# A change to a kernel

A Trainium2 kernel in raw Bass. Each change is traced through the code before it is run; then its result is given, and at the end why.

## The inputs

From the reference program:

~~~python
D_MODEL = 1024
BATCH = 1
SEQ = 512
DEPTH = 1
D_PLE = 256
RWKV_WIDTH = D_MODEL // 2
RWKV_HEAD = 64
RWKV_HEADS = RWKV_WIDTH // RWKV_HEAD
DECAY_LORA = 64
AAA_LORA = 64
GATE_LORA = 128
GN_EPS = RWKV_HEAD * 1e-5
DIFF_WIDTH = D_MODEL // 2
DIFF_HEADS = 4
DIFF_HEAD_DIM = DIFF_WIDTH // DIFF_HEADS // 2
SUBLN_EPS = 1e-5
Q_BLOCK = 128
D_FF = 4 * D_MODEL
NORM_EPS = 1e-6
RWKV_COLS = 3 * RWKV_WIDTH + DECAY_LORA + AAA_LORA + GATE_LORA
ATTN_COLS = 3 * DIFF_WIDTH
GATE_COLS = 2 * D_MODEL
IN_COLS = RWKV_COLS + ATTN_COLS + GATE_COLS
PLE_DIM = 256
EPS = 1e-6
GLA_HEADS = 4
GLA_DK = D_MODEL // 2 // GLA_HEADS
GLA_DV = D_MODEL // GLA_HEADS
GLA_RANK = 16
GLA_TAU = 16.0
GLA_CHUNK = 64
GLA_QK_W = GLA_HEADS * GLA_DK
GLA_V_W = GLA_HEADS * GLA_DV
ATT_GROUPS = ((128, 1), (512, 4), (2048, 16))
ATT_HEADS_PER_GROUP = 4
ATT_HEAD_DIM = 128
N_ATT_GROUPS = len(ATT_GROUPS)
N_ATT_HEADS = N_ATT_GROUPS * ATT_HEADS_PER_GROUP
ATT_W = ATT_HEADS_PER_GROUP * ATT_HEAD_DIM
def setup_inputs(seed=0):
    out = dict(first_inputs(seed))
    for name, value in second_inputs(seed + 1).items():
        if name != "x":
            out[name + "_2"] = value
    return out
def setup_inputs(seed=0):
    import zlib
    import numpy as np
    out = dict(_drawn_inputs(seed))
    spreads = {}
    factors = {'rwkv_w2': 8.0,
     'rwkv_a0': 3.804,
     'rwkv_a2': 4.272,
     'rwkv_k_k': 6.357,
     'rwkv_k_a': 3.326,
     'rwkv_lnx_w': 3.485,
     'rwkv_lnx_b': 8.0,
     'lam_k1': 2.745,
     'lam_k2': 4.305,
     'norm_ple_g': 7.851,
     'ln1_2': 4.016,
     'b_a_2': 3.345,
     'gla_gn_2': 22.068,
     'ln2_2': 12.078,
     'ln3_2': 200.0,
     'ln_f_2': 22.675,
     'p_2': 8.0,
     'w_pp_2': 8.0,
     'w_pg_2': 8.0,
     'rel_bias_2': 6.071}
    for name, (base, spread) in spreads.items():
        noise = np.random.default_rng([zlib.crc32(name.encode()), seed]).standard_normal(out[name].shape)
        drawn = base * np.exp(spread * noise) if base else spread * noise
        out[name] = jnp.asarray(drawn.astype(out[name].dtype))
    for name, factor in factors.items():
        out[name] = (out[name] * factor).astype(out[name].dtype)
    return out
~~~

## The kernel

This version passes the check below. Parts that the changes do not touch are left out, as marked.

~~~python
import math
from contextlib import ExitStack
import numpy as np
import concourse.bass as bass
from concourse import mybir
F32 = mybir.dt.float32
F32R = mybir.dt.float32r
ALU = mybir.AluOpType
ACT = mybir.ActivationFunctionType
AX_X = mybir.AxisListType.X
P = 128
SEQ = 512
TT = SEQ // P
D = 1024
DT = D // P
RW = 512
RT = RW // P
NH = 8
HN = 64
CH = 64
NC = SEQ // CH
# ... lines 22 to 45 left out
NWORK = 49
# ... lines 47 to 59 left out
for _name, _n in (("ident", P), ("upper_diag", P), ("head_ones", P), ("ones", P), ("ident64", HN),
                  ("before", CH), ("upto", CH), ("pair", CH), ("low", CH * len(LEVELS))):
# ... lines 62 to 114 left out
def both(*name):
    return [(*name, g) for g in range(2)]
def chunk_jobs():
    j = [("tr", 3, 0)] + both("LQ", 0)
    for t in range(TT):
        s = t - 1
        j += both("T0", t) + (both("w", s) if t else []) + both("X", t, 1)
        j += both("MQ", t) + ([] if t else [("tr", 0, 0)])
        for n in range(1, LAST):
            j += both("T", t, n) + beside(t, n) + both("X", t, n + 1) + [("TT", t, n)] + behind(t, n)
        j += both("TT", t, LAST)
    t = TT - 1
    j += [SLICED] + both("w", t) + [MIDGATE] + both("gh", t) + both("rr", t) + both("yl", t)
    return j + [("st", 2 * t)] + [("lg", m) for m in range(RT)] + [("yf", t)]
def beside(t, n):
# ... lines 130 to 144 stand in the diff
    return range(2 * t, 2 * t + (2 if t < TT - 1 else 1))
def value_jobs():
    return [("v2", g, e, t) for g in VALUE_GROUPS for e in range(2) for t in range(TT)]
def head_jobs(h):
# ... lines 149 to 152 left out
        jobs = head_jobs(h + 1) if h < 3 else [("gg", i) for i in range(6)]
# ... lines 154 to 222 left out
def two_blocks(nc, stream, xT, pT, p2T, vecs, cons, dist, w2a2, g2, wa2, relc, reltab, scratch, spill, rows):
# ... lines 224 to 226 left out
    for job in order:
        assert job not in place or job == SLICED
# ... lines 229 to 242 left out
    for job in order:
# ... lines 244 to 247 left out
    with ctx:
# ... lines 249 to 260 left out
        work = at_tile("work", 0, [P, NWORK, SEQ])
# ... lines 262 to 282 left out
        bank_drained = [sem(f"bank_drained{b}") for b in range(BANKS)]
# ... lines 284 to 286 left out
        dve_step = sem("dve_step")
        def bank(job):
            return psum[place[job][0]]
        def nth(*job):
            return place[job][0]
        def computed(*job):
            b, use = place[job]
            return bank_full[b], use + 1
        def is_drained(*job):
            b, use = place[job]
            return bank_drained[b], use + 1
        def blocks_to(*job):
            return min(begun[job] + RING, BS["end"])
# ... lines 300 to 302 left out
        def C(name, i=0):
            a, n = CON[name]
            return con[:, a + i * P:a + i * P + min(n, P)]
# ... lines 306 to 308 left out
        def W(i):
            return work[:, i, :] if i < NWORK else hf[:, i - NWORK, :]
# ... lines 311 to 319 left out
        pc = sb("pc", [P, RT, NC])
        ends = sb("ends", [P, RT, NC])
        ident = C("ident")
        R0, K0, V0, A0, KK0, SIG0, CUM0, BO0 = 0, 4, 8, 12, 16, 20, 24, 28
# ... lines 324 to 331 left out
        YL = 10
        ONES = C("ones")
        def tok(q, t):
            return W({0: 36, 1: 38, 2: 35, 3: 39 + t}[q])
# ... lines 336 to 338 left out
        def grp(tile):
            return tile.rearrange("p (m n) -> p m n", m=4)
# ... lines 341 to 348 left out
        QB, QK = [parts(W(45)), parts(W(43))], [parts(W(46)), parts(nr[:, 1, :])]
        WG = [grp(W(8)), grp(W(9))]
# ... lines 351 to 399 left out
        def _(sp):
# ... lines 401 to 420 left out
            for b in range(TT):
                for q in range(2):
                    sp.wait_ge(*is_drained("fin", b, q))
                    sp.dma_start(rows[b * P:(b + 1) * P, q * SEQ:(q + 1) * SEQ], W(ROWS + 2 * b + q)).then_inc(sem("stored"), 16)
            sp.wait_ge(sem("stored"), 16 * DT)
        @block.gpsimd
        def _(pool):
            pool.wait_ge(sem("x_in3"), 16)
            pool.dma_start(con[:, :], cons).then_inc(sem("con_in"), 16)
            pool.dma_start(work[:, 16, :], dist).then_inc(sem("dist_in"), 16)
# ... lines 431 to 438 left out
            pool.dma_start(work[0:33, 32:35, 0:RELW], relc).then_inc(sem("relc_in"), 16)
            pool.wait_ge(*is_drained("wo", 1, DT - 1))
            pool.dma_start(work[:, 35:37, :], pT.rearrange("(k p) t -> p k t", p=P)).then_inc(sem("p_in"), 16)
            for m in range(RT):
                pool.dma_start(g2_sb[32 * m:32 * m + 16, m * P:(m + 1) * P], wa2[:, m * P:(m + 1) * P]).then_inc(sem("wa2_in"), 16)
            for g in range(3):
                pool.wait_ge(*is_drained("rel", g))
                pool.dma_start(scratch[4 * g:4 * g + 4, 0:RELW], work[4 * g:4 * g + 4, 40 + g, 0:RELW]).then_inc(sem("rel_rows"), 16)
            pool.wait_ge(sem("rel_rows"), 16 * 3)
            for g in range(3):
                copies = (P if g == 0 else 40) - 1
                pool.dma_start(scratch[4 * g:4 * g + 4, RELW:RELW + copies * RELW].rearrange("c (p n) -> c p n", n=RELW),
                               scratch[4 * g:4 * g + 4, 0:RELW].unsqueeze(1).broadcast_to([4, copies, RELW])).then_inc(sem("rel_out"), 16)
# ... lines 452 to 477 left out
            pool.dma_start(work[:, 35:37, :], p2T.rearrange("(k p) t -> p k t", p=P)).then_inc(sem("p2_in"), 16)
            pool.wait_ge(sem("p2_in"), 16)
        @block.tensor
        def _(pe):
            state = {"next": 0, "release": 0, "used": 0}
            def take(*job):
                assert order[state["next"]] == job, (order[state["next"]], job)
                state["next"] += 1
                b, use = place[job]
                if use:
                    pe.wait_ge(bank_drained[b], use)
                return psum[b]
# ... lines 490 to 492 left out
                pe.wait_ge(sem("split_lo"), index + 1)
# ... lines 494 to 572 left out
            def project_together(jobs, hi, lo, hi_ready, lo_ready):
                outs = [take(*job) for job in jobs]
# ... lines 575 to 591 left out
            def single(job, pairs, cols=SEQ, parts=P):
                for i, (out, lhsT, rhs, start, stop) in enumerate(pairs):
                    ins = mm(out, lhsT, rhs, start, stop, i == len(pairs) - 1)
                ins.then_inc(bank_full[nth(*job)], 1)
# ... lines 596 to 688 left out
            def turn_tile(q, t):
                out = take("tr", q, t)
                for m in range(RT):
                    ins = pe.transpose(out[:, m * P:(m + 1) * P],
                                       work[:, FEAT[q] + m, t * P:(t + 1) * P], ident)
                ins.then_inc(bank_full[nth("tr", q, t)], 1)
# ... lines 695 to 708 left out
            def rows(k):
                return slice(64 * k, 64 * k + 64)
            def cell(q0, g, m, c):
                return work[rows(g), q0 + m, c * CH:(c + 1) * CH]
            def head(tile, m, g):
                return tile[:, (2 * m + g) * HN:(2 * m + g + 1) * HN]
            def side_by_side(jobs, steps):
                end = {which: n for n, (which, *_) in enumerate(steps)}
                for n, (which, out, lhsT, rhs, start, stop) in enumerate(steps):
                    ins = mm(out, lhsT, rhs, start, stop, n == end[which])
                    if n == end[which]:
                        ins.then_inc(bank_full[nth(*jobs[which])], 1)
            CORNERS = ((0, 0), (1, 1), (0, 1), (1, 0))
            DIAGONAL = ((0, 0), (1, 1)), ((1, 0), (0, 1))
            def both_products(name, t, lq):
                jobs = both(name, t)
                outs = [take(*job) for job in jobs]
                side_by_side(jobs, [(g, outs[g][rows(c), m * P:(m + 1) * P], cell(lq, g, m, 2 * t + c),
                                     work[rows(g), R0 + m:KK0 + m + 1:KK0 - R0, (2 * t + c) * CH:(2 * t + c + 1) * CH],
                                     True, True) for m in range(4) for g, c in CORNERS])
            def times(jobs, left, right):
                outs = [take(*job) for job in jobs]
                side_by_side(jobs, [(g, outs[g][rows(c), m * CH:(m + 1) * CH], left(g, m)[rows(c), :],
                                     right(g, m)[rows(c), :], True, True)
                                    for phase in DIAGONAL for m in range(4) for c, g in phase])
            def first_inverse(t):
                pe.wait_ge(sem("lower"), 2 * t + 2)
                times(both("T0", t), lambda g, m: LTB[t % 2][:, g, m, :], lambda g, m: C("ident64"))
            def off_diagonal(t, n):
# ... lines 738 to 740 left out
                if n == 1:
                    times(both("X", t, n), lambda g, m: lower_t[:, g, m, :], lambda g, m: TB[:, g, m, :])
                    return
                jobs = both("X", t, n)
                outs = [take(*job) for job in jobs]
                side_by_side(jobs, [(c, outs[c][rows(g), m * CH:(m + 1) * CH], lower_t[rows(c), g, m, :],
                                     TB[rows(c), g, m, :], True, True) for m in range(4) for c, g in CORNERS])
            def wider(t, n):
                for g in range(2):
                    pe.wait_ge(*is_drained("X", t, n, g))
                if n == 1:
                    pe.wait_ge(sem("TT0"), t + 1)
                    turned = TTB[t % 2]
                    times(both("T", t, n), lambda g, m: turned[:, g, m, :], lambda g, m: XB[:, g, m, :])
# ... lines 755 to 757 left out
                jobs = both("T" if n < LAST else "TT", t, n)
                outs = [take(*job) for job in jobs]
                left, right = (turned, XB) if n < LAST else (XB, turned)
                side_by_side(jobs, [(g, outs[g][rows(c), m * CH:(m + 1) * CH], left[rows(g), c, m, :],
                                     right[rows(g), c, m, :], True, True) for m in range(4) for g, c in CORNERS])
# ... lines 763 to 769 left out
            def masked_values(t):
                for g in range(2):
                    pe.wait_ge(*is_drained("MQ", t, g))
                pe.wait_ge(*is_drained("tr", 3, t))
                times(both("mv", t), lambda g, m: MB[:, g, m, :], lambda g, m: head(tok(3, t), m, g))
            def solved(t):
                pe.wait_ge(*is_drained("tr", 0, t))
                for g in range(2):
                    pe.wait_ge(*is_drained("mv", t, g))
                    pe.wait_ge(*is_drained("TT", t, LAST, g))
                jobs = both("w", t)
                outs = [grp(take(*job)[:, :]) for job in jobs]
                turned = TTB[t % 2]
                steps = []
                for phase in DIAGONAL:
                    for m in range(4):
                        n = slice((2 * m) * HN, (2 * m + 1) * HN), slice((2 * m + 1) * HN, (2 * m + 2) * HN)
# ... lines 787 to 808 stand in the diff
                    pe.wait_ge(*is_drained("MQ", t, g))
                jobs = both("rr", t)
# ... lines 811 to 825 stand in the diff
                    pe.wait_ge(sem("state"), c - 1)
                out = take("st", c)
                single(("st", c), [(out[rows(g), m * HN:(m + 1) * HN], cell(KK0, g, m, c),
                                    cell(state_at(c)[0], g, m, state_at(c)[1]), True, True)
                                   for m in range(4) for g in range(2)])
            def from_states(t):
                for c in range(2):
                    pe.wait_ge(*is_drained("rr", t, c))
                    pe.wait_ge(*is_drained("gh", t, c))
                if t:
                    pe.wait_ge(sem("state"), 2 * t)
                out = take("yf", t)
                single(("yf", t), [(out[rows(g), m * P + CH * c:m * P + CH * (c + 1)],
                                    cell(state_at(2 * t + c)[0], g, m, state_at(2 * t + c)[1]),
                                    cell(R0, g, m, 2 * t + c), True, True)
                                   for m in range(4) for c in range(0 if t else 1, 2) for g in range(2)])
            turn_tile(3, 0)
            both_products("LQ", 0, A0)
            slices(7)
            first_inverse(0)
            for t in range(TT):
# ... lines 847 to 851 left out
                off_diagonal(t, 1)
                both_products("MQ", t, K0)
                if t == 0:
# ... lines 855 to 875 stand in the diff
                off_diagonal(t, 3)
                turned_wider(t, 2)
# ... lines 878 to 889 stand in the diff
                turned_wider(t, 3)
                if t < TT - 1:
# ... lines 892 to 903 stand in the diff
                wider(t, 5)
                if t < TT - 1:
                    first_inverse(t + 1)
            assert order[state["next"]] == SLICED and passes["done"] == 24
# ... lines 908 to 916 stand in the diff
            for m in range(RT):
                out = take("lg", m)
                single(("lg", m), [(out[:, :], g2_sb[:, m * P:(m + 1) * P], SGD, True, True)])
            from_states(TT - 1)
            for hh in range(4):
                pe.wait_ge(sem("sq_sub"), hh + 1)
                out = take("sl", hh)
                single(("sl", hh), [(out[:, :], ONES, W(TMP + hh), True, True)])
            for m in range(RT):
                pe.wait_ge(*is_drained("yf", TT - 1))
                out = take("mu", m)
                single(("mu", m), [(out[:, :], C("head_ones"), W(Y0 + m), True, True)])
# ... lines 929 to 931 left out
            for m in range(RT):
                pe.wait_ge(sem("sq_y"), m + 1)
                out = take("va", m)
                single(("va", m), [(out[:, :], C("head_ones"), W(TMP + m), True, True)])
# ... lines 936 to 944 left out
            def rel(g):
                out = take("rel", g)
                single(("rel", g), [(out[0:12, 0:RELW], tab[0:33, 0:12], work[0:33, 32 + g, 0:RELW], True, True)])
# ... lines 948 to 1015 left out
            for m in range(RT):
                r = slice(32 * m, 32 * m + 16)
                out = take("z", m)
                single(("z", m), [(out[:, :], g2_sb[r, m * P:(m + 1) * P], work[r, HA, :], True, True)])
            pe.wait_ge(sem("factor"), 1)
            out = take("rt")
            single(("rt",), [(out[:, t:t + 1], factor[:, t * P:(t + 1) * P], ident[:, 0:1], True, True) for t in range(TT)])
# ... lines 1023 to 1032 left out
            for t in range(TT):
                out = take("kt", t)
                for m in range(4):
                    ins = pe.transpose(out[:, m * P:(m + 1) * P], work[:, HK0 + m, t * P:(t + 1) * P], ident)
# ... lines 1037 to 1043 left out
            for t in range(TT):
# ... lines 1045 to 1052 left out
                for hh in range(2):
                    jobs = [("up", c, hh) for c in chunks_of(t)]
                    outs = [take(*job) for job in jobs]
# ... lines 1056 to 1158 left out
        def _(act):
# ... lines 1160 to 1164 left out
            def tick():
                count["step"] += 1
                return 1
# ... lines 1168 to 1227 left out
            f(work[0:64, TANH, :], work[0:64, WDAD, :], ACT.Tanh).then_inc(sem("tanh"), 1)
# ... lines 1229 to 1235 left out
            for m in range(RT):
# ... lines 1237 to 1241 left out
                f(W(A0 + m), bank(("la", m))[:, :], ACT.Sigmoid, bias=V("rwkv_a0", m)).then_inc(bank_drained[nth("la", m)], 1)
# ... lines 1243 to 1262 left out
                act.wait_ge(sem("before"), m + 1)
# ... lines 1264 to 1286 left out
            def copy_out1(i, hh, b):
                split_hi(blocks_to("o", hh, b))
                act.wait_ge(*computed("o", hh, b))
                f(work[:, OB[hh], b * P:(b + 1) * P], bank(("o", hh, b))[:, 0:P], ACT.Copy).then_inc(bank_drained[nth("o", hh, b)], 1)
# ... lines 1291 to 1305 left out
            def copy_tile(q, t):
                split_hi(blocks_to("tr", q, t))
                act.wait_ge(*computed("tr", q, t))
                f(tok(q, t), bank(("tr", q, t))[:, :], ACT.Copy).then_inc(bank_drained[nth("tr", q, t)], 1)
            def copy_half(dst, *job):
                split_hi(blocks_to(*job))
                act.wait_ge(*computed(*job))
                f(dst, bank(job)[:, 0:4 * CH].rearrange("p (m n) -> p m n", m=4), ACT.Copy).then_inc(bank_drained[nth(*job)], 1)
            def copy_wider(t, n):
                for g in range(2):
                    copy_half(TB[:, g, :, :], "T", t, n, g)
# ... lines 1317 to 1321 left out
            def copy_last(t):
                for g in range(2):
                    copy_half(TTB[t % 2][:, g, :, :], "TT", t, LAST, g)
            def copy_values(t):
                for g in range(2):
                    copy_half(MVB[:, g, :, :], "mv", t, g)
            def copy_solved(t):
                for g in range(2):
# ... lines 1330 to 1341 stand in the diff
                f(gate_home(job), gate_home(job), ACT.Sigmoid).then_inc(sem("gates"), 1)
            def square_sub(hh):
                act.wait_ge(*is_drained("o", hh, TT - 1))
# ... lines 1345 to 1349 left out
            copy_tile(3, 0)
            for t in range(TT):
# ... lines 1352 to 1354 left out
                else:
                    copy_tile(0, 0)
                copy_wider(t, 1)
                if t == 0:
# ... lines 1359 to 1384 stand in the diff
                    for i in range(4 * t, min(4 * t + 4, len(GATE_STEPS))):
                        open_gate(i)
                    if t == 1:
                        split_hi(weight_block(SLICED) + RING)
                    if t == 0:
                        act.wait_ge(*computed(*SLICED))
                        f(gate_home(SLICED), bank(SLICED)[:, :], ACT.Sigmoid).then_inc(bank_drained[nth(*SLICED)], 1)
                else:
# ... lines 1393 to 1399 stand in the diff
                act.wait_ge(*computed("lg", m))
                f(W(G0 + m), bank(("lg", m))[:, :], ACT.Copy).then_inc(bank_drained[nth("lg", m)], 1)
            inverse_roots(lambda n: W(TMP + n), [("sl", n) for n in range(4)], P, 1, "root_sub")
            for m in range(RT):
# ... lines 1404 to 1409 left out
            inverse_roots(lambda n: W(8 + n), [("va", n) for n in range(4)], HN, 2, "root_y")
# ... lines 1411 to 1423 left out
            def copy_rel(g):
                split_hi(blocks_to("rel", g))
                act.wait_ge(*computed("rel", g))
                f(work[0:12, 40 + g, 0:RELW], bank(("rel", g))[0:12, 0:RELW], ACT.Copy).then_inc(bank_drained[nth("rel", g)], 1)
# ... lines 1428 to 1536 left out
            def copy_values(dst, *job):
                split_hi(blocks_to(*job))
                act.wait_ge(*computed(*job))
                f(dst[:, 256 * job[-2]:256 * job[-2] + 256], bank(job)[:, 0:256], ACT.Copy,
                  scale=vx[:, FACT + job[-1]:FACT + job[-1] + 1]).then_inc(bank_drained[nth(*job)], 1)
# ... lines 1542 to 1655 left out
        def _(dve):
            count = {"step": 0, "split": 0}
            v = nc.vector
            def tick():
                count["step"] += 1
                return 1
            def split_lo(upto):
                for n in range(count["split"], upto):
                    dve.wait_ge(sem("split_hi"), n + 1)
                    v.tensor_tensor(ring_lo[:, n % RING, :, :], ring[:, n % RING, :, :], ring_hi[:, n % RING, :, :],
                                    ALU.subtract).then_inc(sem("split_lo"), 1)
                count["split"] = max(count["split"], upto)
            def low_part(dst, src, high, announce):
                v.tensor_tensor(dst, src, high, ALU.subtract).then_inc(sem(announce), 1)
            def add_square(n, i):
                if i:
# ... lines 1672 to 1675 left out
                    v.tensor_tensor(total, W(TMP) if i == 1 else total, W(TMP + i % 4),
                                    ALU.add).then_inc(sem("sq_added"), 1)
            def add_weighted(i):
# ... lines 1679 to 1682 left out
                else:
                    dve.wait_ge(sem("weighted"), i)
                    v.scalar_tensor_tensor(out=nr[:, 1, :], in0=W(TMP + i % 4), scalar=w, in1=nr[:, 1, :],
                                           op0=ALU.mult, op1=ALU.add).then_inc(sem("weighted"), 1)
# ... lines 1687 to 1717 left out
            v.tensor_scalar(vx[:, OMU:OMU + 14], vec[:, a:a + 14], -1.0, 1.0, ALU.mult, ALU.add).then_inc(dve_step, tick())
            a = VEC["rwkv_k_a"][0]
            v.tensor_scalar(vx[:, OKA:OKA + 4], vec[:, a:a + 4], -1.0, 1.0, ALU.mult, ALU.add).then_inc(dve_step, tick())
# ... lines 1721 to 1725 left out
            v.tensor_scalar(vx[:, SQW:SQW + DT], vx[:, SQW:SQW + DT], NORM_EPS, None, ALU.add).then_inc(dve_step, tick())
            v.memset(keep[:, :], 1.0).then_inc(dve_step, tick())
            dve.wait_ge(dve_step, count["step"])
            v.memset(keep[:, :].rearrange("p (c n) -> p c n", n=CH)[:, :, 0:1], 0.0).then_inc(dve_step, tick())
# ... lines 1730 to 1738 left out
            v.tensor_scalar(vx[:, NLAM:NLAM + 1], vx[:, LAM:LAM + 1], -1.0, -LAMBDA_INIT, ALU.mult, ALU.add).then_inc(dve_step, tick())
# ... lines 1740 to 1766 left out
            for m in range(RT):
                split_lo(blocks_to("lw", m))
                dve.wait_ge(*is_drained("lw", m))
                v.tensor_tensor_scan(W(CUM0 + m), keep[:, :], W(SIG0 + m), 0.0, ALU.mult, ALU.add).then_inc(dve_step, tick())
                dve.wait_ge(dve_step, count["step"])
                v.tensor_tensor(W(SIG0 + m), W(CUM0 + m), W(SIG0 + m), ALU.subtract).then_inc(sem("before"), 1)
            split_lo(blocks_to("rw", 11))
            dve.wait_ge(*is_drained("rw", 11))
            for m in range(RT):
                v.tensor_scalar(W(KK0 + m), W(K0 + m), V("rwkv_k_k", m), None, ALU.mult).then_inc(dve_step, tick())
# ... lines 1777 to 1780 left out
            for m in range(RT):
                split_lo(weight_block(("qk", 2 + m)) + 2)
                dve.wait_ge(sem("inverse_k"), m + 1)
                v.tensor_tensor(W(KK0 + m), W(KK0 + m), W(BO0 + m), ALU.mult).then_inc(dve_step, tick())
# ... lines 1785 to 1787 left out
                v.tensor_scalar(W(BO0 + m), W(A0 + m), V("rwkv_k_a", m), vx[:, OKA + m:OKA + m + 1],
                                           ALU.mult, ALU.add).then_inc(dve_step, tick())
# ... lines 1790 to 1794 left out
                v.tensor_tensor(W(A0 + m), W(KK0 + m), W(A0 + m), ALU.mult).then_inc(dve_step, tick())
            for m in range(RT):
                dve.wait_ge(sem("p_before"), m + 1)
                v.scalar_tensor_tensor(out=W(KK0 + m), in0=W(KK0 + m), scalar=-1.0, in1=W(SIG0 + m),
# ... lines 1799 to 1804 left out
            for m in range(RT):
                dve.wait_ge(sem("p_inverse"), m + 1)
                v.tensor_tensor(W(A0 + m), W(A0 + m), W(SIG0 + m), ALU.mult).then_inc(dve_step, tick())
                v.tensor_tensor(W(K0 + m), W(K0 + m), W(SIG0 + m), ALU.mult).then_inc(dve_step, tick())
                dve.wait_ge(sem("p_upto"), m + 1)
                v.tensor_copy(pc[:, m, :], W(CUM0 + m).rearrange("p (c n) -> p c n", n=CH)[:, :, CH - 1]).then_inc(dve_step, tick())
                v.tensor_tensor(W(R0 + m), W(R0 + m), W(CUM0 + m), ALU.mult).then_inc(sem("hats"), 1)
            def mask1(i, hh, b):
                n = (b + 1) * P
                for c in range(2):
# ... lines 1815 to 1821 left out
                    ins = v.tensor_tensor_reduce(t, bank(("s", hh, b, c))[:, 0:n], bias[:, hh, SEQ - n:SEQ], 1.0, -3e38,
                                                 ALU.add, ALU.max, s[:, 0:1])
# ... lines 1824 to 1827 left out
            def mix1(i, hh, b):
# ... lines 1829 to 1838 left out
                v.scalar_tensor_tensor(out=t0, in0=t1, scalar=s1[:, 4:5], in1=t0, op0=ALU.mult, op1=ALU.add).then_inc(sem("attn1"), 1)
# ... lines 1840 to 1844 left out
            def heads(c):
                return c.unsqueeze(1).broadcast_to([P, 4, P])
            def cells(q0, g, c):
                return work[64 * g:64 * g + 64, q0:q0 + 4, c * CH:(c + 1) * CH]
            def quarter(bank_):
                return bank_[:, 0:4 * CH].rearrange("p (m n) -> p m n", m=4)
# ... lines 1851 to 1859 left out
                v.tensor_tensor(dst, pair_of(bank(job))[:, 1, :, :], mask64("before"), ALU.mult).then_inc(dve_step, tick())
                v.tensor_tensor(dst_q, pair_of(bank(job))[:, 0, :, :], mask64("upto"),
                                ALU.mult).then_inc(bank_drained[nth(*job)], 1)
            def lower(t):
                for g in range(2):
                    masked_pair(LTB[t % 2][:, g, :, :], QB[t % 2][:, g, :, :], "LQ", t, g)
                dve.wait_ge(dve_step, count["step"])
                for g in range(2):
                    v.tensor_tensor(LTB[t % 2][:, g, :, :], LTB[t % 2][:, g, :, :], mask64("ident64"),
                                    ALU.add).then_inc(sem("lower"), 1)
# ... lines 1870 to 1875 left out
                    masked(TB[:, g, :, :], mask64("low", 0), "T0", t, g)
            def off_diagonal(t, n):
                for g in range(2):
                    masked(XB[:, g, :, :], mask64("low", n), "X", t, n, g)
# ... lines 1880 to 1895 stand in the diff
                    split_lo(blocks_to("rr", t, c))
                    dve.wait_ge(*computed("rr", t, c))
                    r = work[:, R0:R0 + 4, ch * CH:(ch + 1) * CH]
                    v.tensor_tensor(r, quarter(bank(("rr", t, c))), r, ALU.add).then_inc(bank_drained[nth("rr", t, c)], 1)
            def next_state(c):
                split_lo(blocks_to("st", c))
                dve.wait_ge(*computed("st", c))
                here = work[:, K0:K0 + 4, c * CH:(c + 1) * CH]
                v.tensor_tensor(here, quarter(bank(("st", c))), pc[:, :, c:c + 1].broadcast_to([P, 4, HN]),
                                ALU.mult).then_inc(bank_drained[nth("st", c)], 1)
                dve.wait_ge(*is_drained("st", c))
                v.tensor_tensor(here, here, work[:, A0:A0 + 4, c * CH:(c + 1) * CH], ALU.add).then_inc(sem("state"), 1)
            def outputs(t):
                for c in range(2):
                    split_lo(blocks_to("yl", t, c))
                    dve.wait_ge(*is_drained("yl", t, c))
                split_lo(blocks_to("yf", t))
                dve.wait_ge(*computed("yf", t))
                lo = 0 if t else CH
                if t == 0:
                    v.tensor_copy(work[:, Y0:Y0 + 4, 0:CH], grp(W(YL))[:, :, 0:CH]).then_inc(dve_step, tick())
                v.tensor_tensor(work[:, Y0:Y0 + 4, t * P + lo:(t + 1) * P],
                                grp(bank(("yf", t))[:, :])[:, :, lo:P], grp(W(YL))[:, :, lo:P],
                                ALU.add).then_inc(bank_drained[nth("yf", t)], 1)
# ... lines 1920 to 1922 left out
            for t in range(TT):
                s = t - 1
                off_diagonal(t, 1)
                values_masked(t)
# ... lines 1927 to 1935 stand in the diff
                    next_state(2 * s)
                off_diagonal(t, 4)
                if t < TT - 1:
# ... lines 1939 to 1941 left out
                    first_turned(t + 1)
                if t:
                    outputs(s)
# ... lines 1945 to 1951 stand in the diff
            split_lo(blocks_to("sl", 3))
            for hh in range(4):
                dve.wait_ge(sem("root_sub"), hh + 1)
                v.scalar_tensor_tensor(out=W(OB[hh]), in0=W(OB[hh]), scalar=vx[:, G08:G08 + 1], in1=W(TMP + hh),
                                            op0=ALU.mult, op1=ALU.mult).then_inc(sem("ob"), 1)
            for m in range(RT):
                split_lo(blocks_to("mu", m))
                dve.wait_ge(*computed("mu", m))
                v.scalar_tensor_tensor(out=W(Y0 + m), in0=bank(("mu", m))[:, :], scalar=-1.0 / HN, in1=W(Y0 + m),
                                             op0=ALU.mult, op1=ALU.add).then_inc(bank_drained[nth("mu", m)], 1)
            for m in range(RT):
                split_lo(blocks_to("lg", m))
                dve.wait_ge(*is_drained("lg", m))
                v.scalar_tensor_tensor(out=W(BO0 + m), in0=W(BO0 + m), scalar=V("rwkv_lnx_b", m), in1=W(G0 + m),
                                       op0=ALU.add, op1=ALU.mult).then_inc(sem("biased"), 1)
# ... lines 1967 to 1970 left out
            for m in range(RT):
# ... lines 1972 to 1976 left out
                v.tensor_tensor(W(Y0 + m), W(Y0 + m), W(BO0 + m), ALU.add).then_inc(sem("oa"), 1)
# ... lines 1978 to 1985 left out
            def merge(blk, m, a, gate_a, b, gate_b, temp):
# ... lines 1987 to 1996 left out
                v.tensor_tensor(W(MERGED + m), temp[m % 2], temp[2 + m % 2], ALU.add).then_inc(sem(f"merged{blk}"), 1)
# ... lines 1998 to 2012 left out
            def tail(blk):
                n0 = 1 if blk == 1 else 5
                for m in range(DT):
# ... lines 2016 to 2018 left out
                    v.tensor_tensor(xt(m), bank(("wo", blk, m))[:, :], xt(m), ALU.add).then_inc(bank_drained[nth("wo", blk, m)], 1)
# ... lines 2020 to 2025 left out
                for half in range(2):
# ... lines 2027 to 2043 left out
                    for m in range(DT):
# ... lines 2045 to 2048 left out
                        v.tensor_tensor(xt(m), xt(m), W(32 + m % 2), ALU.add).then_inc(sem(f"x2_{blk}"), 1)
# ... lines 2050 to 2055 left out
                def opened(m):
# ... lines 2057 to 2060 left out
                    v.tensor_tensor(xt(m), xt(m), W(m), ALU.add).then_inc(sem(f"x3_{blk}"), 1)
# ... lines 2062 to 2092 left out
            def last_opened(half):
# ... lines 2094 to 2097 left out
                v.tensor_tensor(x[:, DT - 1, cols], x[:, DT - 1, cols], W(DT - 1)[:, cols], ALU.add).then_inc(sem("x3_2"), 1)
# ... lines 2099 to 2124 left out
            for m in range(RT):
                split_lo(blocks_to("z", m))
                dve.wait_ge(*computed("z", m))
                v.tensor_scalar(W(Z0 + m), bank(("z", m))[:, :], V("b_a_2", m), None, ALU.add).then_inc(bank_drained[nth("z", m)], 1)
# ... lines 2129 to 2133 left out
            for m in range(RT):
# ... lines 2135 to 2138 left out
                v.tensor_tensor_scan(W(CUMB + m), keep[:, :], W(Z0 + m), 0.0, ALU.mult, ALU.add).then_inc(sem("cum2"), 1)
# ... lines 2140 to 2148 left out
            for m in range(RT):
                split_lo(blocks_to("hq", 3))
                dve.wait_ge(sem("e_inv"), m + 1)
                v.tensor_copy(dc[:, m, :], chunks(W(E0 + m))[:, :, CH - 1]).then_inc(dve_step, tick())
# ... lines 2153 to 2158 left out
                v.tensor_copy(ends[:, m, :], chunks(W(CUMB + m))[:, :, CH - 1]).then_inc(dve_step, tick())
# ... lines 2160 to 2202 left out
            for t in range(TT):
                split_lo(blocks_to("gat", t))
                dve.wait_ge(*computed("gat", t))
                v.tensor_tensor(grp(W(TMP + t)), grp(bank(("gat", t))[:, :]), heads(C("upper_diag")), ALU.mult).then_inc(bank_drained[nth("gat", t)], 1)
# ... lines 2207 to 2231 left out
            def mask2(i, h, t):
# ... lines 2233 to 2241 left out
                v.tensor_tensor_reduce(p[:, 0:near], b[:, 0:near], bias[:, h // 2, at + 2 * P - near:at + 2 * P], 1.0, -3e38,
                                       ALU.add, ALU.max, s[:, 0:1]).then_inc(dve_step, tick())
                v.tensor_tensor_reduce(pair(p), pair(b), bias[:, 2:4, h * P + P - far:h * P + P], 1.0, -3e38,
                                       ALU.add, ALU.max, s[:, 1:2]).then_inc(bank_drained[nth("s2", h, t)], 1)
# ... lines 2246 to 2339 left out
def weight_stream(a):
# ... lines 2341 to 2371 left out
    rows = []
# ... lines 2373 to 2379 left out
    for job in pairs + [job for job in value_jobs() if job[-1] == 0]:
# ... lines 2381 to 2393 left out
def kernel(**inputs):
# ... lines 2395 to 2417 left out
    rows = nc.dram_tensor("rows", (SEQ, D), F32, kind="ExternalOutput").ap()
# ... lines 2419 to 2421 left out
~~~

## The check

Each version is built for the chip and then run in the instruction-level simulator with its race detector on. The run must end, and the outputs must be finite and agree with the reference within bounds. A version can fail by a data race, a semaphore race, a deadlock, NaN or inf, wrong values, a read of memory that it has not written, or a refusal by the build. The simulator fills memory that was never written with NaN and refuses most reads of bytes that still belong to an earlier tile.

## Change 1, to the kernel above

~~~diff
--- before.py
+++ after.py
@@ -130,15 +130,15 @@
     s = t - 1
     if t == 0:
         return {1: [("tr", 1, 0), ("tr", 2, 0)], 2: [("tr", 3, 2), ("tr", 3, 3)], 3: [], 4: []}[n]
-    return {1: both("gh", s), 2: [("tr", 1, t), ("tr", 2, t)], 3: both("mv", t), 4: [("yf", s)]}[n]
+    return {1: [("gh", s, 0)], 2: both("rr", s) + [("tr", 1, t)], 3: [("yl", s, 1), ("tr", 2, t)],
+            4: both("mv", t) + [("tr", 0, t)]}[n]
 def behind(t, n):
     s = t - 1
     if n == 3:
         return both("LQ", t + 1) if t < TT - 1 else []
     if t == 0:
         return both("mv", 0) + [("tr", 3, 1)] if n == 1 else []
-    return {1: both("rr", s) + both("yl", s), 2: ([("st", 2 * s)] if s else []) + [("tr", 0, t)],
-            4: [("st", 2 * s + 1)]}[n]
+    return {1: [("gh", s, 1)], 2: ([("st", 2 * s)] if s else []) + [("yl", s, 0)], 4: [("yf", s), ("st", 2 * s + 1)]}[n]
 def late_gates():
     return GATES[len(GATE_STEPS) + 2:]
 def chunks_of(t):
@@ -787,22 +787,22 @@
                         steps += [(g, outs[g][rows(c), m, :], turned[rows(c), g, m, :],
                                    work[rows(c), 36:38, n[g]], True, True) for c, g in phase]
                 side_by_side(jobs, steps)
-            def chunk_updates(t):
-                for g in range(2):
-                    pe.wait_ge(*is_drained("w", t, g))
-                pe.wait_ge(*is_drained("tr", 1, t))
-                pe.wait_ge(*is_drained("tr", 2, t))
-                jobs = both("gh", t)
-                outs = [grp(take(*job)[:, :]) for job in jobs]
+            def chunk_updates(t, c):
+                if c == 0:
+                    for g in range(2):
+                        pe.wait_ge(*is_drained("w", t, g))
+                    pe.wait_ge(*is_drained("tr", 1, t))
+                    pe.wait_ge(*is_drained("tr", 2, t))
+                out = grp(take("gh", t, c)[:, :])
                 steps = []
                 for m in range(4):
-                    steps += [(c, outs[c][rows(g), m, 0:HN], WG[g][rows(c), m, 0:HN], head(tok(1, t), m, g)[rows(c), :],
-                               True, True) for c, g in CORNERS]
-                    steps += [(c, outs[c][rows(g), m, HN:P], head(tok(1, t), m, g)[rows(c), :], WG[g][rows(c), m, HN:P],
-                               True, False) for c, g in CORNERS]
-                    steps += [(c, outs[c][rows(g), m, HN:P], head(tok(2, t), m, g)[rows(c), :],
-                               head(tok(3, t), m, g)[rows(c), :], False, True) for c, g in CORNERS]
-                side_by_side(jobs, steps)
+                    steps += [(out[rows(g), m, 0:HN], WG[g][rows(c), m, 0:HN], head(tok(1, t), m, g)[rows(c), :],
+                               True, True) for g in range(2)]
+                    steps += [(out[rows(g), m, HN:P], head(tok(1, t), m, g)[rows(c), :], WG[g][rows(c), m, HN:P],
+                               True, False) for g in range(2)]
+                    steps += [(out[rows(g), m, HN:P], head(tok(2, t), m, g)[rows(c), :], head(tok(3, t), m, g)[rows(c), :],
+                               False, True) for g in range(2)]
+                single(("gh", t, c), steps)
             def readers(t):
                 for g in range(2):
                     pe.wait_ge(*is_drained("LQ", t, g))
@@ -811,15 +811,15 @@
                 outs = [take(*job) for job in jobs]
                 side_by_side(jobs, [(c, outs[c][rows(g), m * CH:(m + 1) * CH], WG[g][rows(c), m, 0:HN],
                                      QB[t % 2][rows(c), g, m, :], True, True) for m in range(4) for c, g in CORNERS])
-                jobs = both("yl", t)
-                outs = [take(*job) for job in jobs]
+            def local_outputs(t, c):
+                out = take("yl", t, c)
                 steps = []
                 for m in range(4):
-                    steps += [(c, outs[c][rows(g), m * CH:(m + 1) * CH], WG[g][rows(c), m, HN:P],
-                               QB[t % 2][rows(c), g, m, :], True, False) for c, g in CORNERS]
-                    steps += [(c, outs[c][rows(g), m * CH:(m + 1) * CH], head(tok(3, t), m, g)[rows(c), :],
-                               QK[t % 2][rows(c), g, m, :], False, True) for c, g in CORNERS]
-                side_by_side(jobs, steps)
+                    steps += [(out[rows(g), m * CH:(m + 1) * CH], WG[g][rows(c), m, HN:P],
+                               QB[t % 2][rows(c), g, m, :], True, False) for g in range(2)]
+                    steps += [(out[rows(g), m * CH:(m + 1) * CH], head(tok(3, t), m, g)[rows(c), :],
+                               QK[t % 2][rows(c), g, m, :], False, True) for g in range(2)]
+                single(("yl", t, c), steps)
             def next_state(c):
                 pe.wait_ge(*is_drained("gh", c // 2, c % 2))
                 if c > 1:
@@ -855,21 +855,21 @@
                     turn_tile(0, 0)
                 wider(t, 1)
                 if t:
-                    chunk_updates(s)
+                    chunk_updates(s, 0)
                 else:
                     turn_tile(1, 0)
                     turn_tile(2, 0)
                 off_diagonal(t, 2)
                 turned_wider(t, 1)
                 if t:
-                    readers(s)
+                    chunk_updates(s, 1)
                 else:
                     masked_values(0)
                     turn_tile(3, 1)
                 wider(t, 2)
                 if t:
+                    readers(s)
                     turn_tile(1, t)
-                    turn_tile(2, t)
                 else:
                     turn_tile(3, 2)
                     turn_tile(3, 3)
@@ -878,12 +878,13 @@
                 if t:
                     if s:
                         next_state(2 * s)
-                    turn_tile(0, t)
+                    local_outputs(s, 0)
                 else:
                     slices(2)
                 wider(t, 3)
                 if t:
-                    masked_values(t)
+                    local_outputs(s, 1)
+                    turn_tile(2, t)
                 else:
                     slices(2)
                 off_diagonal(t, 4)
@@ -892,12 +893,14 @@
                     both_products("LQ", t + 1, A0)
                 wider(t, 4)
                 if t:
-                    from_states(s)
+                    masked_values(t)
+                    turn_tile(0, t)
                 else:
                     slices(2)
                 off_diagonal(t, 5)
                 turned_wider(t, 4)
                 if t:
+                    from_states(s)
                     next_state(2 * s + 1)
                 else:
                     slices(1)
@@ -908,9 +911,12 @@
             state["next"] += 1
             solved(TT - 1)
             gate_third(MIDGATE, 0)
-            chunk_updates(TT - 1)
+            chunk_updates(TT - 1, 0)
+            chunk_updates(TT - 1, 1)
             gate_third(MIDGATE, 1)
             readers(TT - 1)
+            local_outputs(TT - 1, 0)
+            local_outputs(TT - 1, 1)
             gate_third(MIDGATE, 2)
             next_state(2 * TT - 2)
             pe.wait_ge(sem("sgd"), 1)
@@ -1330,12 +1336,11 @@
                     split_hi(blocks_to("w", t, g))
                     act.wait_ge(*computed("w", t, g))
                     f(WG[g], grp(bank(("w", t, g))[:, :]), ACT.Copy).then_inc(bank_drained[nth("w", t, g)], 1)
-            def copy_local(t):
+            def copy_local(t, c):
                 if t:
                     split_hi(blocks_to("yf", t - 1))
                     act.wait_ge(*is_drained("yf", t - 1))
-                for c in range(2):
-                    copy_half(grp(W(YL))[:, :, CH * c:CH * (c + 1)], "yl", t, c)
+                copy_half(grp(W(YL))[:, :, CH * c:CH * (c + 1)], "yl", t, c)
             def open_gate(i):
                 job = GATES[i]
                 act.wait_ge(*is_drained(*job))
@@ -1359,26 +1364,27 @@
                     copy_tile(1, 0)
                     copy_tile(2, 0)
                 copy_turned(t, 1)
-                if t:
-                    copy_local(s)
-                else:
+                if t == 0:
                     copy_values(0)
                     copy_tile(3, 1)
                 copy_wider(t, 2)
                 if t:
                     copy_tile(1, t)
-                    copy_tile(2, t)
                 else:
                     copy_tile(3, 2)
                     copy_tile(3, 3)
                 copy_turned(t, 2)
                 if t:
-                    copy_tile(0, t)
+                    copy_local(s, 0)
                 copy_wider(t, 3)
                 if t:
-                    copy_values(t)
+                    copy_local(s, 1)
+                    copy_tile(2, t)
                 copy_turned(t, 3)
                 copy_wider(t, 4)
+                if t:
+                    copy_values(t)
+                    copy_tile(0, t)
                 copy_turned(t, 4)
                 copy_last(t)
                 if t < TT - 1:
@@ -1393,7 +1399,8 @@
                     for hh in range(4):
                         square_sub(hh)
             copy_solved(TT - 1)
-            copy_local(TT - 1)
+            copy_local(TT - 1, 0)
+            copy_local(TT - 1, 1)
             gate(MIDGATE)
             for m in range(RT):
                 split_hi(blocks_to("lg", m))
@@ -1880,16 +1887,15 @@
             def values_masked(t):
                 for g in range(2):
                     masked_pair(MB[:, g, :, :], QK[t % 2][:, g, :, :], "MQ", t, g)
-            def chunk_updates(t):
-                for c in range(2):
-                    ch = 2 * t + c
-                    split_lo(blocks_to("gh", t, c))
-                    dve.wait_ge(*computed("gh", t, c))
-                    o = grp(bank(("gh", t, c))[:, :])
-                    v.tensor_tensor(work[:, KK0:KK0 + 4, ch * CH:(ch + 1) * CH], o[:, :, 0:HN],
-                                             C("ident64").unsqueeze(1).broadcast_to([P, 4, HN]), ALU.add).then_inc(dve_step, tick())
-                    v.tensor_tensor(work[:, A0:A0 + 4, ch * CH:(ch + 1) * CH], o[:, :, HN:P],
-                                          pc[:, :, ch:ch + 1].broadcast_to([P, 4, HN]), ALU.mult).then_inc(bank_drained[nth("gh", t, c)], 1)
+            def chunk_updates(t, c):
+                ch = 2 * t + c
+                split_lo(blocks_to("gh", t, c))
+                dve.wait_ge(*computed("gh", t, c))
+                o = grp(bank(("gh", t, c))[:, :])
+                v.tensor_tensor(work[:, KK0:KK0 + 4, ch * CH:(ch + 1) * CH], o[:, :, 0:HN],
+                                C("ident64").unsqueeze(1).broadcast_to([P, 4, HN]), ALU.add).then_inc(dve_step, tick())
+                v.tensor_tensor(work[:, A0:A0 + 4, ch * CH:(ch + 1) * CH], o[:, :, HN:P],
+                                pc[:, :, ch:ch + 1].broadcast_to([P, 4, HN]), ALU.mult).then_inc(bank_drained[nth("gh", t, c)], 1)
             def readers(t):
                 for c in range(2):
                     ch = 2 * t + c
@@ -1927,9 +1933,10 @@
                 if t == 2:
                     split_lo(weight_block(SLICED) + RING)
                 if t:
-                    chunk_updates(s)
+                    chunk_updates(s, 0)
                 off_diagonal(t, 2)
                 if t:
+                    chunk_updates(s, 1)
                     readers(s)
                 off_diagonal(t, 3)
                 if s > 0:
@@ -1945,7 +1952,8 @@
                     next_state(2 * s + 1)
                 if t < TT - 1:
                     first_inverse(t + 1)
-            chunk_updates(TT - 1)
+            chunk_updates(TT - 1, 0)
+            chunk_updates(TT - 1, 1)
             readers(TT - 1)
             next_state(2 * TT - 2)
             outputs(TT - 1)
~~~

### Trace

1. Inventory, in diff order.
- `beside` / `behind`: reorder the jobs of trips t≥1, which fixes the bank and use of each in `place`.
- PE `chunk_updates(t, c)`: one gh job per call; reads WG (W8, W9), tok 1 (W38), tok 2 (W35), tok 3 (39+t).
- PE `readers` loses yl; `local_outputs(t, c)` gains it; reads WG, QB, QK, tok 3.
- PE main loop and tail: calls reordered.
- ACT `copy_local(t, c)`: writes half of `W(YL)` (W10). ACT loop and tail reordered.
- DVE `chunk_updates(t, c)`: writes KK0 and A0 chunk 2t+c. DVE loop: gh 1 now follows X 2; tail calls both halves.

2. Does `take`'s assertion on `order` hold? With s=t-1, the list for t=2 reads: T0, w 1, X 1, MQ; T 1, gh(1,0), X 2, TT 1, gh(1,1); T 2, rr 1, tr(1,2), X 3, TT 2, st 2, yl(1,0); T 3, yl(1,1), tr(2,2), X 4, TT 3, LQ 3; T 4, mv 2, tr(0,2), X 5, TT 4, yf 1, st 3; TT 5. The PE calls run `wider 1`, `chunk_updates(s, 0)`, `off_diagonal 2`, `turned_wider 1`, `chunk_updates(s, 1)`, `wider 2`, `readers`, `turn_tile(1, t)`, X 3, TT 2, `next_state(2 * s)`, `local_outputs(s, 0)`, `wider 3`, `local_outputs(s, 1)`, `turn_tile(2, t)`, and so on to `from_states(s)`, `next_state(2 * s + 1)`. It is the same sequence. At t=1, `if s` drops st 0 in both. At t=3, LQ drops in both. The tail asks gh 0, gh 1, rr pair, yl 0, yl 1, st 6, lg, yf 3, matching `both("gh", t) + both("rr", t) + both("yl", t)`. The job set is unchanged.

3. Can a bank wait form a cycle? `take` waits on the previous use being drained, so an evacuating engine must not sit behind a later job that itself waits for that drain. ACT takes w, T 1, TT 1, T 2, tr 1, TT 2, yl 0, T 3, yl 1, tr 2, TT 3, T 4, mv, tr 0, TT 4, TT 5: PE's order exactly. DVE takes X 1, MQ, gh 0, X 2, gh 1, rr, X 3, st 2s, X 4, then the unprinted lines 1939 to 1941 with LQ among them, yf, st 2s+1, and `first_inverse` (T0 of t+1).

4. PE now issues X 5 before yf. Does DVE wait for yf before draining X 5? The hunk numbering puts `outputs(s)` at 1944 and `next_state(2 * s + 1)` at 1945, so no X 5 call stands between or directly after them. `off_diagonal(t, 5)` can only lie in 1939 to 1941, before `outputs(s)`. Those lines are left out, yet the printed neighbours leave no other place, and T0 of t+1 comes after. DVE also follows PE's order. Cross-waits: `outputs` needs yl drained by ACT, and both yl jobs precede yf by far. `copy_local(s, c)` needs yf s-1, finished in the previous trip. No cycle appears.

5. Does the split gh keep its inputs ordered? Call c=0 waits on w for both g and on tr 1 and tr 2; call c=1 follows it in the same PE stream, so those waits still cover it. Tokens overwritten later: `copy_tile(1, t)` writes W38 after tr(1,t), which PE issues after gh(s,1). `copy_tile(2, t)` writes W35 after tr(2,t), also after gh(s,1). The Trainium skill's tensor page says matmuls complete in program order, so `computed` of the transpose covers those reads. Closed.

6. Is anything overwritten under the later yl reads? They read WG, QB[s%2], QK[s%2] and tok(3,s). WG is next written after w t, in trip t+1. QB[s%2] is written by `lower(t+1)` (same parity) only after LQ t+1, which PE issues after yl(s,1). For t=2: QB[1] is read by yl 1, and LQ 3 follows it. QK[s%2] is next written at MQ t+1. The PE waits on LQ s and MQ s remain in `readers`, ahead of both yl calls; `gate_third` in the tail changes nothing there. Closed by that issue order.

7. W36:38 for `solved`: tr 0 goes to W36, and the slice `work[rows(c), 36:38, ...]` takes the masked values beside it. In trip t both are copied after T 4, long after w s read them; `solved(t)` in trip t+1, or in the tail, waits on both drains. MB is read later by mv t, but its next printed write is at MQ t+1, behind mv t on PE. The home of MB is among left-out lines; printed lines show no other writer.

8. PSUM groups. In one yl bank, each m starts rows 0-63 and 64-127, then accumulates each, before the next m starts. PSUM start flags clear bank × quadrant, and no open group is cleared. In gh the HN:P group starts after the closed 0:HN product and accumulates before the next start. Could different row tiles meet in one bank quadrant? Every operand has `rows(c)` with c fixed per bank, and the two g outputs occupy separate quadrants. `single` receives five-element tuples and increments once on the last matmul, and `is_drained` still counts one per use.

9. State chain. st 1 reads `state_at(1)`, apparently A0 chunk 0, while `next_state(1)` waits on gh(0,1); `from_states(0)` just before it waits on gh(0,0) and gh(0,1). For t=2, `from_states(1)` waits state≥2, given by DVE `next_state(2)` after X 3; st 3 waits state≥2 as well. For t=3, st 4 waits 3 and yf 2 waits 4. Updates to KK0, A0, R0 and K0 touch chunks of s, while transposes and products of t read columns of t. No overlap.

10. YL: `copy_local(1, 0)` waits yf 0, whose increment stands after the t=0 `tensor_copy` of `W(YL)` on DVE and after the add. Both c calls carry the wait. `outputs` waits both yl drains. In the tail ACT waits yf 2, drained in trip 3. The old combined call is replaced at every printed site, tail included.

11. Weighing: the riskiest new access is the late yl read of QB[s%2] against `lower(t+1)`; yl(s,1) being issued ahead of LQ t+1 closes it. The remaining exposure is the unprinted aliases and lines 1939 to 1941. The forecast is a pass.

Verdict before the run: it passes the check (chance of passing: 89 in 100).

### Result

The version passed the check. It also gave the right result on a Trainium2 chip.

## Why change 1 passed

A near version failed with a data race:

~~~text
RaceCondition: Single-core race (core 0)
READ(work_49) without proper synchronization with prior op WRITE(work_49) which is DVE instruction #407, but this READ is only synchronized with DVE instructions through #405.
Prior Instruction I-15090 : DVE TensorTensor out=[dt.float32@work_49_set+23040:[[25088, 128], [1, 256]]] in=[dt.float32@bank7_set:[[512, 128], [128, 4], [1, 64]], dt.float32@con_set+640:[[1152, 128], [0, 4], [1, 64]]] op=AluOpType.mult  update:S[bank_drained7]++1
[cut]
~~~

From that version to this one:

~~~diff
--- before.py
+++ after.py
@@ -131,6 +131,6 @@
     if t == 0:
         return {1: [("tr", 1, 0), ("tr", 2, 0)], 2: [("tr", 3, 2), ("tr", 3, 3)], 3: [], 4: []}[n]
-    return {1: [("gh", s, 0)], 2: both("rr", s) + [("tr", 1, t)], 3: both("mv", t) + [("tr", 2, t)],
-            4: [("yl", s, 1), ("tr", 0, t)]}[n]
+    return {1: [("gh", s, 0)], 2: both("rr", s) + [("tr", 1, t)], 3: [("yl", s, 1), ("tr", 2, t)],
+            4: both("mv", t) + [("tr", 0, t)]}[n]
 def behind(t, n):
     s = t - 1
@@ -884,5 +884,5 @@
                 wider(t, 3)
                 if t:
-                    masked_values(t)
+                    local_outputs(s, 1)
                     turn_tile(2, t)
                 else:
@@ -894,5 +894,5 @@
                 wider(t, 4)
                 if t:
-                    local_outputs(s, 1)
+                    masked_values(t)
                     turn_tile(0, t)
                 else:
@@ -1379,10 +1379,10 @@
                 copy_wider(t, 3)
                 if t:
-                    copy_values(t)
+                    copy_local(s, 1)
                     copy_tile(2, t)
                 copy_turned(t, 3)
                 copy_wider(t, 4)
                 if t:
-                    copy_local(s, 1)
+                    copy_values(t)
                     copy_tile(0, t)
                 copy_turned(t, 4)
~~~

The tight place is the late read of `QB[t % 2]` by `local_outputs(s, 1)`. `lower(t + 1)` rewrites `QB[s%2]`, since t+1 and s have equal parity. It drains LQ t+1, which PE issues through `both_products("LQ", t + 1, A0)`. Here yl(s,1) follows `wider(t, 3)` and so precedes that product. The Trainium skill's tensor engine page states that matmuls complete in program order, so a full LQ bank means the yl reads are done.

The near version issued `local_outputs(s, 1)` after `wider(t, 4)`, behind LQ t+1. DVE could then overwrite the buffer before PE read it. Its message fits. Offset 23040 is 45 × 512, the tile of `QB[0]`. Constant offset 640 is "upto", the mask of the `dst_q` write in `masked_pair`, and the instruction increments `bank_drained7`. The write is therefore LQ 2, g=0, in trip t=1. The message does not name the reader; likely it is a matmul of yl(0,1). The READ was ordered only through #405, the write is #407. Ordering that READ after #407 with a wait would not restore the old values, which yl(0,1) needs.

In the earlier kernel both yl jobs stood before `wider(t, 2)`, also ahead of LQ t+1.

The trace in hindsight. Step 6 decided the case: it named the `QB[s%2]` reuse and closed it by yl(s,1) being issued ahead of LQ t+1, which is exactly the order that the near version broke. Step 4 placed the X 5 drain by line numbering inside left-out lines; the pass settles that no deadlock follows from it in the simulator. Step 7 left the home of MB open and step 9 said "apparently A0 chunk 0"; the pass shows no fault there in the simulator, and the separate chip run gave the right result. The wait in `masked_pair` on the full bank is also unprinted, and step 6 rests on it.

To carry over. When a read of a buffer alternating by t % 2 is moved later in a software pipeline, check that it is still issued before the matmul whose drain rewrites the same parity, here LQ t+1 against yl(s,1).
